# A change to a kernel

A Trainium2 kernel in Tile. Each change is traced through the code before it is run; then its result is given, and at the end why.

## The inputs

From the reference program:

~~~python
D_MODEL = 2048
BATCH = 1
SEQ = 256
DEPTH = 1
NSA_HEADS = 16
NSA_KV_GROUPS = 4
NSA_HEAD_DIM = 128
CMP_BLOCK = 32
CMP_STRIDE = 16
SLC_BLOCK = 64
SLC_TOP_N = 16
WINDOW = 512
WIN_Q_BLOCK = 128
SLC_Q_CHUNK = 32
RET_HEADS = 8
RET_KEY_DIM = 128
RET_VAL_DIM = 256
RET_CHUNK = 128
D_FF = 5632
N_ADA = 9
EPS = 1e-6
SEL_FORCE = 1e4
NSA_WIDTH = NSA_HEADS * NSA_HEAD_DIM
KV_WIDTH = NSA_KV_GROUPS * NSA_HEAD_DIM
RET_QK_WIDTH = RET_HEADS * RET_KEY_DIM
RET_V_WIDTH = RET_HEADS * RET_VAL_DIM
IN_SPLITS = (NSA_WIDTH, 6 * KV_WIDTH, 3 * NSA_HEADS, RET_QK_WIDTH, RET_QK_WIDTH, RET_V_WIDTH, RET_V_WIDTH, D_MODEL, D_MODEL)
N_IN = sum(IN_SPLITS)
kernel_name = 'hybrid_nsa_retention_macaron'
_drawn_inputs = setup_inputs
def setup_inputs(seed: int = 0) -> dict:
    key = jax.random.key(seed)
    ks = jax.random.split(key, 20)
    f32 = jnp.float32
    dh = NSA_HEAD_DIM
    def nrm(k, shape, fan_in):
        return jax.random.normal(k, shape, f32) * (fan_in ** -0.5)
    return {
        'x': jax.random.normal(ks[0], (BATCH, SEQ, D_MODEL), f32),
        'c': jax.random.normal(ks[1], (BATCH, D_MODEL), f32),
        'w_ada': 0.5 * nrm(ks[2], (DEPTH, D_MODEL, N_ADA * D_MODEL), D_MODEL),
        'b_ada': 0.01 * jax.random.normal(ks[3], (DEPTH, N_ADA * D_MODEL), f32),
        'g_norm': 1.0 + 0.02 * jax.random.normal(ks[4], (DEPTH, 3, D_MODEL), f32),
        'w_ffn_gate': nrm(ks[5], (DEPTH, 2, D_MODEL, D_FF), D_MODEL),
        'w_ffn_up': nrm(ks[6], (DEPTH, 2, D_MODEL, D_FF), D_MODEL),
        'w_ffn_down': nrm(ks[7], (DEPTH, 2, D_FF, D_MODEL), D_FF),
        'w_in': nrm(ks[8], (DEPTH, D_MODEL, N_IN), D_MODEL),
        'g_qk': 1.0 + 0.02 * jax.random.normal(ks[9], (DEPTH, 4, dh), f32),
        'cmp_pos': 0.02 * jax.random.normal(ks[10], (DEPTH, 2, CMP_BLOCK, dh), f32),
        'cmp_w1': nrm(ks[11], (DEPTH, 2, CMP_BLOCK * dh, dh), CMP_BLOCK * dh),
        'cmp_b1': 0.01 * jax.random.normal(ks[12], (DEPTH, 2, dh), f32),
        'cmp_w2': nrm(ks[13], (DEPTH, 2, dh, dh), dh),
        'ret_gn_gain': 1.0 + 0.02 * jax.random.normal(ks[14], (DEPTH, RET_HEADS, RET_VAL_DIM), f32),
        'w_proj_nsa': nrm(ks[15], (DEPTH, NSA_WIDTH, D_MODEL), NSA_WIDTH),
        'w_proj_ret': nrm(ks[16], (DEPTH, RET_V_WIDTH, D_MODEL), RET_V_WIDTH),
        'w_out': nrm(ks[17], (DEPTH, D_MODEL, D_MODEL), D_MODEL),
    }
def setup_inputs(seed=0):
    import zlib
    import numpy as np
    out = dict(_drawn_inputs(seed))
    spreads = {}
    factors = {'b_ada': 6.18,
     'g_norm': 8.0,
     'g_qk': 8.0,
     'cmp_pos': 8.0,
     'cmp_b1': 8.0,
     'ret_gn_gain': 8.0}
    for name, (base, spread) in spreads.items():
        noise = np.random.default_rng([zlib.crc32(name.encode()), seed]).standard_normal(out[name].shape)
        drawn = base * np.exp(spread * noise) if base else spread * noise
        out[name] = __import__('jax').numpy.asarray(drawn.astype(out[name].dtype))
    for name, factor in factors.items():
        out[name] = (out[name] * factor).astype(out[name].dtype)
    return out
~~~

## The kernel

This version passes the check below. Parts that the changes do not touch are left out, as marked.

~~~python
import math
from collections import deque
from contextlib import ExitStack
import numpy as np
import concourse.bass as bass
import concourse.tile as tile
from concourse import mybir
from concourse._compat import with_exitstack
F32 = mybir.dt.float32
F32R = mybir.dt.float32r
AF = mybir.ActivationFunctionType
ALU = mybir.AluOpType
AX = mybir.AxisListType
PSUM = bass.MemoryType.PSUM
P = 128
D = 2048
KT = D // P
S = 256
DFF = 5632
NCH = 512
EPS = 1e-6
TINY = float(np.finfo(np.float32).tiny)
HEADS, GROUPS, DH = 16, 4, 128
NCMP = (S - 32) // 16 + 1
RH, DK, DV = 8, 128, 256
O_KV, O_GL = 2048, 5120
O_QR, O_KR, O_VR, O_GR, O_GA, O_GB = 5168, 6192, 7216, 9264, 11312, 13360
RAW, PREP = 6, 3
SLOPES = [2.0 ** (-8.0 * (i + 1) / HEADS) for i in range(HEADS)]
C_ID, C_D, C_BC, C_MC, C_END = 0, 128, 384, 384 + 2 * HEADS * NCMP, 384 + 2 * HEADS * NCMP + 2 * NCMP
def constants():
    k = np.zeros((P, C_END), np.float64)
    k[:, C_ID:C_ID + P] = np.eye(P)
    q, j = np.arange(P)[:, None], np.arange(S)[None, :]
    dist = P + q - j
    k[:, C_D:C_D + S] = np.where(dist >= 0, dist, 1e32)
    t = np.arange(S).reshape(2, P).T[:, :, None]
    start = 16 * np.arange(NCMP)[None, None, :]
    valid = start + 31 <= t
    sl = np.array(SLOPES)[None, None, :, None]
    bias = -sl * (t - (start + 15.5))[:, :, None, :]
    k[:, C_BC:C_MC] = np.where(valid[:, :, None, :], bias, -1e30).reshape(P, -1)
    k[:, C_MC:C_END] = valid.reshape(P, -1)
    lg = np.log1p(-np.exp2(-5.0 - np.arange(RH)))
    diff = np.arange(S)[None, :] - np.arange(P)[:, None]
    dec = np.where(diff[:, None, :] >= 0, np.exp(lg[None, :, None] * np.maximum(diff, 0)[:, None, :]), 0.0)
    return k.astype(np.float32), (dec * DK ** -0.5).astype(np.float32)
@with_exitstack
def block_kernel(ctx: ExitStack, tc: tile.TileContext, I, konst, decay, out):
    nc = tc.nc
    x_d = I["x"][0]
    ctx.enter_context(tc.manual_schedule())
    cp = ctx.enter_context(tc.tile_pool(name="cp", bufs=1))
    wp = ctx.enter_context(tc.tile_pool(name="wp", bufs=PREP))
    ap_ = ctx.enter_context(tc.tile_pool(name="ap", bufs=9))
    tp = ctx.enter_context(tc.tile_pool(name="tp", bufs=2))
    sp = ctx.enter_context(tc.tile_pool(name="sp", bufs=3))
    pp = ctx.enter_context(tc.tile_pool(name="pp", bufs=4, space=PSUM))
    def act_hi(dt=F32R):
        return ap_.tile([P, 4, S], dt, tag="ahi", name="ahi")
    def act_lo(dt=F32R):
        return ap_.tile([P, 4, S], dt, tag="alo", name="alo")
    def t4(shape=(P, 2, NCH)):
        return tp.tile(list(shape), F32, tag="t4", name="t4", bufs=8)
    def t2(shape=(P, NCH)):
        return tp.tile(list(shape), F32, tag="t2", name="t2", bufs=6)
    def small(n, tag):
        return sp.tile([P, n], F32, tag=tag, name=tag)
    def mx(shape=(P, NCH)):
        return pp.tile(list(shape), F32, tag="mx", name="mx")
    def accb():
        return pp.tile([P, NCH], F32, tag="acc", name="accb")
    items, micro = [], deque()
    def weights(src, nk, n, fn):
        items.append(("w", src, nk, n, fn))
    def push(*fns):
        micro.extend(fns)
    def drain():
        while micro:
            f = micro.popleft()
            if f:
                f()
    def split(raw_ap, hi_ap, lo_ap):
        nc.scalar.activation(hi_ap, raw_ap, AF.Copy)
        nc.vector.tensor_tensor(lo_ap, raw_ap, hi_ap.bitcast(F32), op=ALU.subtract)
    def run():
        stream = [it for it in items if it[0] in "wa"]
        raws, split_, st = {}, {}, {"dma": 0, "prep": 0, "w": 0}
        def dma():
            i = st["dma"]
            _, src, nk, n, _ = stream[i]
            raw = wp.tile([P, 2 * NCH], F32, tag="raw", name="raw", bufs=RAW)
# ... lines 93 to 102 left out
        def prep():
            i = st["prep"]
            kind, _, nk, n, fn = stream[i]
            raw = raws.pop(i)
            if kind == "w":
                hi = wp.tile([P, 2 * NCH], F32R, tag="whi", name="whi")
                lo = wp.tile([P, 2 * NCH], F32R, tag="wlo", name="wlo")
                split(raw[:, :nk * n], hi[:, :nk * n], lo[:, :nk * n])
                split_[i] = (hi[:, :nk * n].rearrange("p (a n) -> p a n", a=nk),
                             lo[:, :nk * n].rearrange("p (a n) -> p a n", a=nk))
                st["w"] += 1
            else:
                fn(raw[:, :nk * n].rearrange("p (a n) -> p a n", a=nk))
            st["prep"] += 1
            if st["dma"] < len(stream):
                dma()
        for _ in range(RAW):
            dma()
        at, nw = 0, 0
        for it in items:
            if it[0] == "do":
                it[1]()
                continue
            while st["prep"] < len(stream) and (st["prep"] <= at or st["w"] < nw + PREP):
                if stream[st["prep"]][0] == "w" and st["w"] >= nw + PREP:
                    break
                prep()
            if it[0] == "w":
                it[4](*split_.pop(at))
                nw += 1
                if micro:
                    f = micro.popleft()
                    if f:
                        f()
            at += 1
        drain()
    def rows(src, kt, nk, c0, n):
        return src[kt * P:(kt + nk) * P, c0:c0 + n].rearrange("(a p) n -> p a n", p=P)
    def unit(ps, act, kts, nk, n, K, hi, lo):
        for a in range(nk):
            kt = kts + a
            for t in range(2):
                xh, xl = act(kt, t)
                o = ps[t][:, :n]
                nc.tensor.matmul(o, xh, hi[:, a, :], start=kt == 0, stop=False)
                nc.tensor.matmul(o, xh, lo[:, a, :], start=False, stop=False)
                nc.tensor.matmul(o, xl, hi[:, a, :], start=False, stop=kt == K - 1)
    def chunk(act, src, K, n, done, nk=2, banks=accb):
        ps = []
        def step(kt):
            def f(hi, lo):
                if kt == 0:
                    for _ in range(2):
                        ps.append(banks())
                unit(ps, act, kt, nk, n, K, hi, lo)
                if kt + nk == K:
                    done(ps)
            return f
        return [("w", src(kt, nk), nk, n, step(kt)) for kt in range(0, K, nk)]
    def acts(his, los):
        def f(kt, t):
            return his[kt // 4][:, kt % 4, t * P:(t + 1) * P], los[kt // 4][:, kt % 4, t * P:(t + 1) * P]
        return f
    kc = cp.tile([P, C_END], F32, name="kc")
    nc.sync.dma_start(kc, konst)
    ident = kc[:, C_ID:C_ID + P]
    dist = kc[:, C_D:C_D + S]
    bias_c = kc[:, C_BC:C_MC].rearrange("p (t h c) -> p t h c", t=2, h=HEADS)
    mask_c = kc[:, C_MC:C_END].rearrange("p (t c) -> p t c", t=2)
    r1 = t2([P, P])
    r2 = t2([P, P])
    nc.sync.dma_start(r1[0:16], I["c"].rearrange("b (k p) -> (b k) p", p=P))
    x = cp.tile([P, 2, D], F32, name="x")
    for t in range(2):
        nc.sync.dma_start(x[:, t], x_d[t * P:(t + 1) * P, :])
    nc.sync.dma_start(r1[16:64], I["g_norm"][0].rearrange("i (k p) -> (i k) p", p=P))
    nc.sync.dma_start(r1[64:128], I["cmp_pos"][0].rearrange("i j p -> (i j) p"))
    b_rows = I["b_ada"].rearrange("b (i k p) -> (b i k) p", k=KT, p=P)
    nc.vector.memset(r2, 0.0)
    for i in range(3):
        nc.sync.dma_start(r2[32 * i:32 * i + 32], b_rows[48 * i:48 * i + 32])
    nc.sync.dma_start(r2[96:100], I["g_qk"][0])
    nc.sync.dma_start(r2[100:102], I["cmp_b1"][0])
    nc.sync.dma_start(r2[102:118], I["ret_gn_gain"][0].rearrange("h (a p) -> (h a) p", p=P))
    w2 = cp.tile([P, 2, DH], F32, name="w2")
    nc.sync.dma_start(w2, I["cmp_w2"][0].rearrange("i e f -> e i f"))
    ones = cp.tile([P, P], F32, name="ones")
    nc.vector.memset(ones, 1.0)
    mhalf = cp.tile([P, 8], F32, name="mhalf")
    nc.vector.memset(mhalf, -0.5)
    cols = cp.tile([P, 2 * P], F32, name="cols")
    for i, r in enumerate((r1, r2)):
        ps = mx([P, P])
        nc.tensor.transpose(ps, r, ident)
        nc.vector.tensor_copy(cols[:, i * P:(i + 1) * P], ps)
    cond = cp.tile([P, KT], F32, name="cond")
    nc.scalar.activation(cond, cols[:, 0:16], AF.Silu)
    g_norm = cols[:, 16:64].rearrange("p (i k) -> p i k", i=3)
    pos = cols[:, 64:128].rearrange("p (i j) -> p i j", i=2)
    b_col = cols[:, 128:224].rearrange("p (i k) -> p i k", i=6)
    g_qk = cols[:, 224:228]
    b1 = cols[:, 228:230]
    gain = cols[:, 230:246]
    gq = cp.tile([P, 1], F32, name="gq")
    nc.vector.tensor_scalar(gq, g_qk[:, 0:1], DH ** -0.5, None, op0=ALU.mult)
    mod = cp.tile([P, 2, KT], F32, name="mod")
    gates = cp.tile([P, 2, 48], F32, name="gates")
    ss = cp.tile([P, 2, 4], F32, name="ss")
    gt = cp.tile([P, D], F32, name="gt")
    def rsqrt_mean(o, ssq, n):
        w = o.shape[-1]
        nc.gpsimd.tensor_scalar(o, ssq, 1.0 / n, EPS, op0=ALU.mult, op1=ALU.add)
        nc.gpsimd.tensor_tensor(o, o, mhalf[:, :w], op=ALU.pow)
    def ada(i, n, done):
        box = []
        def step(kt):
            def f(raw):
                if kt == 0:
                    box.append(cp.tile([P, NCH], F32, tag="aacc", name="aacc", bufs=2))
                for a in range(2):
                    k = cond[:, kt + a:kt + a + 1]
                    if kt + a == 0:
                        nc.vector.tensor_scalar(box[0], raw[:, a], k, None, op0=ALU.mult)
                    else:
                        nc.vector.scalar_tensor_tensor(box[0], raw[:, a], k, box[0], op0=ALU.mult, op1=ALU.add)
            return f
        its = [("a", rows(I["w_ada"][0], kt, 2, i * D + n * NCH, NCH), 2, NCH, step(kt)) for kt in range(0, KT, 2)]
        return its + [("do", lambda: done(box[0]))]
    def ada_cols(i, n):
        lay, scale = divmod(i, 3)
        def done(acc):
            ps = mx([P, NCH])
            for k in range(4):
                nc.tensor.matmul(ps[:, k:k + 1], acc[:, k * P:(k + 1) * P], ones[:, 0:1], start=True, stop=True)
            o = mod[:, scale, 4 * n:4 * n + 4]
            nc.vector.tensor_tensor(o, ps[:, 0:4], b_col[:, 2 * lay + scale, 4 * n:4 * n + 4], op=ALU.add)
            if scale:
                nc.vector.scalar_tensor_tensor(o, o, 1.0, g_norm[:, lay, 4 * n:4 * n + 4], op0=ALU.add, op1=ALU.mult)
        return ada(i, n, done)
    def ada_gate(i, n, factor):
        br = []
        def load():
            br.append(t2([P, NCH]))
            c0 = i * D + n * NCH
            nc.sync.dma_start(br[0][0:1, :], I["b_ada"][0:1, c0:c0 + NCH])
        def done(acc):
            ps = mx()
            nc.tensor.matmul(ps, ones, acc, start=True, stop=False)
            nc.tensor.matmul(ps, ones[0:1, :], br[0][0:1, :], start=False, stop=True)
            nc.scalar.activation(gt[:, n * NCH:(n + 1) * NCH], ps, AF.Copy, scale=factor)
        return [("do", load)] + ada(i, n, done)
    def interleave(main, fill, units):
        o, k, w = [], 0, 0
        nf = sum(f[0] == "a" for f in fill)
        given = 0
        for it in main:
            o.append(it)
            if it[0] == "w":
                w += 1
                while k < len(fill) and (given < nf * w / units or fill[k][0] == "do"):
                    given += fill[k][0] == "a"
                    o.append(fill[k])
                    k += 1
        return o + fill[k:]
    def square(t, n):
        j = t2()
        nc.scalar.activation(j, x[:, t, n * NCH:(n + 1) * NCH], AF.Square, accum_out=ss[:, t, n:n + 1])
    def rstd_x():
        r = small(2, "rx")
        nc.vector.tensor_reduce(r, ss, axis=AX.X, op=ALU.add)
        rsqrt_mean(r, r, D)
        return r
    def modulate(src, n, lay, his, los):
        h32 = t4([P, 4, S])
        for k in range(4):
            kt = 4 * n + k
            nc.vector.tensor_scalar(h32[:, k], src(k), mod[:, 1, kt:kt + 1], mod[:, 0, kt:kt + 1],
                                    op0=ALU.mult, op1=ALU.add)
        hi = act_hi()
        lo = act_lo()
        split(h32, hi, lo)
        his.append(hi)
        los.append(lo)
    def x_transposed(r, n):
        xs = t4()
        for t in range(2):
            nc.vector.tensor_scalar(xs[:, t], x[:, t, n * NCH:(n + 1) * NCH], r[:, t:t + 1], None, op0=ALU.mult)
        return to_banks(lambda t, k: xs[:, t, k * P:(k + 1) * P])
    def to_banks(src):
        banks = []
        for b in range(2):
            ps = mx([P, 2, S])
            for a in range(2):
                for t in range(2):
                    nc.tensor.transpose(ps[:, a, t * P:(t + 1) * P], src(t, 2 * b + a), ident)
            banks.append(ps)
        return banks
    def norm(lay, his, los):
        r = rstd_x()
        for n in range(4):
            banks = x_transposed(r, n)
            modulate(lambda k: banks[k // 2][:, k % 2], n, lay, his, los)
    def split_banks(banks, hi, lo, scale=None):
        for b, ps in enumerate(banks):
            h = hi[:, 2 * b:2 * b + 2]
            nc.scalar.activation(h, ps, AF.Copy)
            nc.vector.tensor_tensor(lo[:, 2 * b:2 * b + 2], ps, h.bitcast(F32), op=ALU.subtract)
    def add_x(ps, n, last):
        for t in range(2):
            y = t2()
            nc.vector.tensor_tensor(y, ps[t], gt[:, n * NCH:(n + 1) * NCH], op=ALU.mult)
            xs = x[:, t, n * NCH:(n + 1) * NCH]
            nc.gpsimd.tensor_tensor(xs, xs, y, op=ALU.add)
            if last:
                last(t, n)
    def ffn(l, his, los, last, first=None):
        act = acts(his, los)
        wg, wu, wd = (I[k][0, l] for k in ("w_ffn_gate", "w_ffn_up", "w_ffn_down"))
        sg, shi, slo = {}, {}, {}
        def src(w, c):
            return lambda kt, nk: rows(w, kt, nk, c * NCH, NCH)
        def gate_done(c):
            def f(ps):
                sg[c] = t4()
                for t in range(2):
                    nc.scalar.activation(sg[c][:, t], ps[t], AF.Silu)
            return f
        def up_done(c):
            def f(ps):
                g = sg.pop(c)
                for t in range(2):
                    nc.vector.tensor_tensor(g[:, t], ps[t], g[:, t], op=ALU.mult)
                def tr():
                    shi[c] = act_hi()
                    slo[c] = act_lo()
                    banks = to_banks(lambda t, k: g[:, t, k * P:(k + 1) * P])
                    split_banks(banks, shi[c], slo[c])
                push(None, tr)
            return f
        def pair(c):
            g = [] if first and c < 1 else chunk(act, src(wg, c), KT, NCH, gate_done(c))
            u = chunk(act, src(wu, c), KT, NCH, up_done(c))
            return g, u
        its = []
        groups = ((0, 1, 2, 3), (4, 5, 6, 7), (8, 9, 10))
        if first:
            g0 = chunk(act, src(wg, 0), KT, NCH, gate_done(0))
            u0 = chunk(act, src(wu, 0), KT, NCH, up_done(0))
            g1 = chunk(act, src(wg, 1), KT, NCH, gate_done(1), banks=mx)
            for j in range(4):
                its += first(j)
                for q in (g0, u0, g1):
                    its += q[2 * j:2 * j + 2]
        for gi, group in enumerate(groups):
            for c in group:
                if not (first and c < 2):
                    its += chunk(act, src(wg, c), KT, NCH, gate_done(c))
                if not (first and c < 1):
                    its += chunk(act, src(wu, c), KT, NCH, up_done(c))
            for n in range(4):
                def dact(kt, t, group=group):
                    c = group[kt // 4]
                    return (shi[c][:, kt % 4, t * P:(t + 1) * P], slo[c][:, kt % 4, t * P:(t + 1) * P])
                def ddone(ps, n=n, fin=last if gi == 2 else None):
                    add_x(ps, n, fin)
                k0 = group[0] * 4
                its += chunk(dact, lambda kt, nk, k0=k0, n=n: rows(wd, k0 + kt, nk, n * NCH, NCH),
                             4 * len(group), NCH, ddone)
        return its
    for t in range(2):
        for n in range(4):
            square(t, n)
    xT = cp.tile([P, KT, S], F32, tag="big", name="xT")
    r = rstd_x()
    for n in range(4):
        banks = x_transposed(r, n)
        for b in range(2):
            nc.scalar.activation(xT[:, 4 * n + 2 * b:4 * n + 2 * b + 2], banks[b], AF.Copy)
    h1, l1 = [], []
    def first(j):
        def mk():
            modulate(lambda k: xT[:, 4 * j + k], j, 0, h1, l1)
        return ada_cols(1, j) + ada_cols(0, j) + [("do", mk)]
    f1 = ffn(0, h1, l1, square, first)
    head, w = [], 0
    while w < 24:
        head.append(f1.pop(0))
        w += head[-1][0] == "w"
    items.extend(head)
    fill = [it for n in range(4) for it in ada_gate(2, n, 0.5)]
    body = f1[:48 + 8]
    items.extend(interleave(f1[:40], fill, 40))
    fill = [it for i in (3, 4) for n in range(4) for it in ada_cols(i, n)]
    items.extend(interleave(f1[40:], fill, len(f1) - 44))
    u_hi, u_lo = [], []
    w1 = [[], []]
    for i in range(2):
        def ld(i=i):
            for b in range(4):
                w = act_hi(F32) if i == 0 else act_lo(F32)
                w = w.rearrange("p a s -> p (a s)").rearrange("p (j e) -> p j e", e=DH)
                nc.sync.dma_start(w, I["cmp_w1"][0, i, b * 8 * P:(b + 1) * 8 * P, :].rearrange("(j p) e -> p j e", p=P))
                w1[i].append(w)
        at = len(items) - 10 - 8 * i
        items.insert(at, ("do", ld))
    items.append(("do", lambda: (drain(), norm(1, u_hi, u_lo))))
    u = acts(u_hi, u_lo)
    win = I["w_in"][0]
    mix = []
    def in_chunk(c0, n, done, nk=2):
        return chunk(u, lambda kt, k: rows(win, kt, k, c0, n), KT, n, done, nk)
    def seg_chunk(c0, width, s, g, n, done):
        def src(kt, nk):
            v = win[kt * P:(kt + nk) * P, c0:c0 + width * s].rearrange("(a p) (s w) -> p a s w", p=P, s=s)
            return v[:, :, :, g * n:(g + 1) * n]
        return chunk(u, src, KT, s * n, done)
    def evac(ps, func=AF.Copy):
        o = t4()
        for t in range(2):
            nc.scalar.activation(o[:, t], ps[t], func)
        return o
    kcT = cp.tile([P, GROUPS * NCMP], F32, name="kcT")
    vc = cp.tile([P, GROUPS, DH], F32, name="vc")
    def compress(i):
        def done(ps):
            z = evac(ps)
            box = {}
            def tr():
                zT = t4([P, 4, S])
                banks = to_banks(lambda t, k: z[:, t, k * P:(k + 1) * P])
                for b in range(2):
                    nc.vector.tensor_copy(zT[:, 2 * b:2 * b + 2], banks[b])
                zp = []
                for h in range(2):
                    zz = t4([P, GROUPS, NCMP, 16])
                    src = bass.AP(tensor=zT.tensor, offset=zT.offset + 16 * h,
                                  ap=[list(zT.ap[0]), [S, GROUPS], [16, NCMP], [1, 16]])
                    pb = pos[:, i, 16 * h:16 * h + 16][:, None, None, :].to_broadcast([P, GROUPS, NCMP, 16])
                    nc.vector.tensor_tensor(zz, src, pb, op=ALU.add)
                    zp.append(zz)
                box["zp"] = zp
            def first_layer(b):
                def f():
                    if b == 0:
                        box["ps"] = mx()
                    for jj in range(8):
                        j = 8 * b + jj
                        nc.tensor.matmul(box["ps"][:, :60], w1[i][b][:, jj, :],
                                         box["zp"][j // 16][:, :, :, j % 16], start=j == 0, stop=j == 31)
                    if b == 3:
                        g = small(60, "g60")
                        nc.scalar.activation(g, box["ps"][:, :60], AF.Gelu_apprx_tanh, bias=b1[:, i:i + 1])
                        box["g"] = g
                return f
            def second_layer():
                g = box["g"]
                ps2 = mx()
                if i == 1:
                    for k in range(GROUPS):
                        nc.tensor.matmul(ps2[0:NCMP, k * DH:(k + 1) * DH], g[:, k * NCMP:(k + 1) * NCMP],
                                         w2[:, 1, :], start=True, stop=True)
                    nc.vector.tensor_copy(vc[0:NCMP], ps2[0:NCMP, :].rearrange("p (g d) -> p g d", g=GROUPS))
                    return
                nc.tensor.matmul(ps2[0:60, :DH], g, w2[:, 0, :], start=True, stop=True)
                kn = t2([P, DH])
                junk = t2([P, DH])
                sc = small(1, "s1")
                nc.vector.tensor_copy(kn[0:60], ps2[0:60, :DH])
                nc.vector.scalar_tensor_tensor(junk[0:60], kn[0:60], 1.0, kn[0:60], op0=ALU.mult, op1=ALU.mult,
                                               accum_out=sc[0:60])
                nc.gpsimd.tensor_scalar(sc[0:60], sc[0:60], 1.0 / DH, EPS, op0=ALU.mult, op1=ALU.add)
                nc.gpsimd.tensor_tensor(sc[0:60], sc[0:60], mhalf[0:60, 0:1], op=ALU.pow)
                nc.vector.tensor_scalar(kn[0:60], kn[0:60], sc[0:60], None, op0=ALU.mult)
                box["kn"] = kn
            def to_kcT():
                ps3 = mx()
                nc.tensor.transpose(ps3[:, :60], box["kn"][0:60, :], ident[0:60, 0:60])
                nc.vector.tensor_scalar(kcT, ps3[:, :60], g_qk[:, 1:2], None, op0=ALU.mult)
            push(tr, None, *[first_layer(b) for b in range(4)], None, second_layer)
            if i == 0:
                push(None, to_kcT)
        return done
    def gl_done(ps):
        for t in range(2):
            nc.scalar.activation(gates[:, t], ps[t][:, :48], AF.Sigmoid)
    mix += in_chunk(O_KV, NCH, compress(0))
    mix += in_chunk(O_KV + NCH, NCH, compress(1))
    mix += in_chunk(O_GL, 48, gl_done, nk=16)
    o_hi, o_lo = [], []
    def normed(src, n):
        sc = small(8, "s8")
        junk = t2([P, DH])
        for i, s in enumerate(src):
            nc.vector.scalar_tensor_tensor(junk, s, 1.0, s, op0=ALU.mult, op1=ALU.mult, accum_out=sc[:, i:i + 1])
        rsqrt_mean(sc[:, :n], sc[:, :n], DH)
        return sc
    def attention(g):
        box = {}
        B3 = [P, 4, DH]
        def kv_done(ps):
            kv = evac(ps)
            box["kv"] = kv
            for t in range(2):
                ks = [kv[:, t, s * DH:(s + 1) * DH] for s in (0, 2)]
                sc = normed(ks, 2)
                for i, k in enumerate(ks):
                    nc.gpsimd.tensor_scalar(k, k, sc[:, i:i + 1], None, op0=ALU.mult)
        def q_done(ps):
            q = evac(ps)
# ... lines 512 to 526 left out
        def q_tr():
            qT = t4([P, 4, S])
            banks = to_banks(lambda t, k: box["q"][:, t, k * DH:(k + 1) * DH])
            for b in range(2):
                nc.vector.tensor_scalar(qT[:, 2 * b:2 * b + 2], banks[b], gq, None, op0=ALU.mult)
            box["qT"] = qT
        def weigh(p, sums, gate, n):
            nc.gpsimd.tensor_scalar(sums, sums, TINY, None, op0=ALU.max)
            nc.vector.reciprocal(sums, sums)
            nc.gpsimd.tensor_tensor(sums, sums, gate, op=ALU.mult)
# ... lines 537 to 562 left out
        def c_tr():
# ... lines 564 to 570 left out
            box["pcT"] = pT
        def scores(br, t):
            def f():
                n = P * (t + 1)
# ... lines 575 to 596 left out
            return f
        def p_tr(br, t):
            def f():
                s = box["p", br, t]
                for j in range(t + 1):
                    ps = mx([P, 4, P])
                    for h in range(4):
                        nc.tensor.transpose(ps[:, h], s[:, h, j * P:(j + 1) * P], ident)
                    pT = t2([P, 4, P])
                    if j:
                        nc.vector.tensor_copy(pT, ps)
                    else:
                        nc.scalar.activation(pT, ps, AF.Copy)
                    box["pT", br, t, j] = pT
            return f
        def pv(t, brs, cmp_):
            def f():
                start = ("o", t) not in box
                if start:
                    box["o", t] = mx()
                ps = box["o", t]
                for br in brs:
                    for j in range(t + 1):
                        nc.tensor.matmul(ps, box["kv"][:, j, (2 * br + 1) * DH:(2 * br + 2) * DH],
                                         box["pT", br, t, j].rearrange("p h q -> p (h q)"), start=start, stop=False)
                        start = False
                if cmp_:
                    nc.tensor.matmul(ps, vc[0:NCMP, g, :], box["pcT"][0:NCMP, t], start=False, stop=True)
                    if t:
                        o_hi.append(act_hi())
                        o_lo.append(act_lo())
                    hi = o_hi[g][:, :, t * P:(t + 1) * P]
                    lo = o_lo[g][:, :, t * P:(t + 1) * P]
                    pq = ps.rearrange("p (h q) -> p h q", h=4)
                    nc.scalar.activation(hi, pq, AF.Copy)
                    nc.vector.tensor_tensor(lo, pq, hi.bitcast(F32), op=ALU.subtract)
# ... lines 633 to 641 left out
    def retention(qd):
        box = {}
        def qk_done(ps):
# ... lines 645 to 647 left out
            box["dec"] = dec
            def tr():
                qkT = t4([P, 4, S])
                banks = to_banks(lambda t, k: qk[:, t, k * P:(k + 1) * P])
                for b in range(2):
                    nc.vector.tensor_copy(qkT[:, 2 * b:2 * b + 2], banks[b])
                box["qkT"] = qkT
            push(None, tr, None, scores(0), scores(1))
        def v_done(ps):
            box["v"] = evac(ps)
        def g_done(ps):
            box["g"] = evac(ps, AF.Silu)
            push(None, y(0), y(1), None, y_tr(0), y_tr(1))
        def scores(h):
            def f():
                qkT, dec = box["qkT"], box["dec"]
                ps = mx()
                nc.tensor.matmul(ps[:, :S], qkT[:, 2 + h, :P], qkT[:, h, :], start=True, stop=True)
                nc.tensor.matmul(ps[:, S:S + P], qkT[:, 2 + h, P:], qkT[:, h, P:], start=True, stop=True)
                sT = t2([P, S + P])
                nc.vector.tensor_tensor(sT[:, :S], ps[:, :S], dec[:, h, :], op=ALU.mult)
                nc.vector.tensor_tensor(sT[:, S:], ps[:, S:S + P], dec[:, h, :P], op=ALU.mult)
                box["s", h] = sT
            return f
        def y(h):
            def f():
                sT, v, G = box["s", h], box["v"], box["g"]
                vh = slice(h * DV, (h + 1) * DV)
                ps = mx([P, 2, DV])
                nc.tensor.matmul(ps[:, 0], sT[:, :P], v[:, 0, vh], start=True, stop=True)
                nc.tensor.matmul(ps[:, 1], sT[:, P:S], v[:, 0, vh], start=True, stop=False)
                nc.tensor.matmul(ps[:, 1], sT[:, S:], v[:, 1, vh], start=False, stop=True)
                st = sp.tile([P, 2, 6], F32, name="bst")
                mv = sp.tile([P, 2, 2], F32, name="bmv")
                rs = small(2, "rs")
                for t in range(2):
                    nc.vector.bn_stats(st[:, t], ps[:, t])
                    nc.vector.bn_aggr(mv[:, t], st[:, t])
                nc.gpsimd.tensor_scalar(rs, mv[:, :, 1], EPS, None, op0=ALU.add)
                nc.gpsimd.tensor_tensor(rs, rs, mhalf[:, :2], op=ALU.pow)
                yn = t2([P, 2, DV])
                for t in range(2):
                    nc.vector.tensor_scalar(yn[:, t], ps[:, t], mv[:, t, 0:1], rs[:, t:t + 1],
                                            op0=ALU.subtract, op1=ALU.mult)
                nc.gpsimd.tensor_tensor(yn, yn, G[:, :, vh], op=ALU.mult)
                box["y", h] = yn
            return f
        def y_tr(h):
            def f():
                yn = box["y", h]
                if h == 0:
                    r_hi.append(act_hi())
                    r_lo.append(act_lo())
                ps = mx([P, 2, S])
                for a in range(2):
                    for t in range(2):
                        nc.tensor.transpose(ps[:, a, t * P:(t + 1) * P], yn[:, t, a * P:(a + 1) * P], ident)
                for a in range(2):
                    kt = 4 * qd + 2 * h + a
                    gc = gain[:, kt:kt + 1]
                    hi, lo = r_hi[qd][:, 2 * h + a], r_lo[qd][:, 2 * h + a]
                    nc.scalar.activation(hi, ps[:, a], AF.Copy, scale=gc)
                    nc.vector.scalar_tensor_tensor(lo, ps[:, a], gc, hi.bitcast(F32), op0=ALU.mult, op1=ALU.subtract)
# ... lines 711 to 715 left out
    A = []
    def proj(w, act, n, done):
        return chunk(act, lambda kt, nk: rows(w, kt, nk, n * NCH, NCH), KT, NCH, done)
    def a_done(n):
        def f(ps):
            if not A:
                A.append(cp.tile([P, 2, D], F32, tag="big", name="A"))
            for t in range(2):
                nc.scalar.activation(A[0][:, t, n * NCH:(n + 1) * NCH], ps[t], AF.Copy)
        return f
    def ga_done(n):
        def f(ps):
            g = evac(ps, AF.Sigmoid)
            a = A[0][:, :, n * NCH:(n + 1) * NCH]
            nc.gpsimd.tensor_tensor(a, a, g, op=ALU.mult)
        return f
    m_hi, m_lo, sgb = [], [], {}
    def gb_done(n):
        def f(ps):
            sgb[n] = evac(ps, AF.Sigmoid)
        return f
    def merge(n):
        def f():
            m_hi.append(act_hi())
            m_lo.append(act_lo())
            banks = to_banks(lambda t, k: A[0][:, t, n * NCH + k * P:n * NCH + (k + 1) * P])
            split_banks(banks, m_hi[n], m_lo[n])
        return f
    def b_done(n):
        def f(ps):
            g = sgb.pop(n)
            a = A[0][:, :, n * NCH:(n + 1) * NCH]
            for t in range(2):
                nc.vector.tensor_tensor(g[:, t], ps[t], g[:, t], op=ALU.mult)
            nc.gpsimd.tensor_tensor(a, a, g, op=ALU.add)
            if n == 0:
                push(None, None, merge(0))
        return f
    for n in range(4):
        mix += proj(I["w_proj_nsa"][0], acts(o_hi, o_lo), n, a_done(n))
    mix += retention(1) + retention(2) + retention(3)
    for n in range(4):
        mix += in_chunk(O_GA + n * NCH, NCH, ga_done(n))
    for n in range(4):
        mix += in_chunk(O_GB + n * NCH, NCH, gb_done(n))
        if n == 3:
            mix.append(("do", lambda: push(merge(1), None, merge(2))))
        mix += proj(I["w_proj_ret"][0], acts(r_hi, r_lo), n, b_done(n))
    mix.append(("do", lambda: push(merge(3))))
    for n in range(4):
        mix += proj(I["w_out"][0], acts(m_hi, m_lo), n, lambda ps, n=n: add_x(ps, n, square))
    fill = [it for n in range(4) for it in ada_gate(5, n, 1.0)]
    fill += [it for i in (6, 7) for n in range(4) for it in ada_cols(i, n)]
    items.extend(interleave(mix, fill, 250))
    h3, l3 = [], []
    items.append(("do", lambda: (drain(), norm(2, h3, l3))))
    def store(t, n):
        nc.sync.dma_start(out[0, t * P:(t + 1) * P, n * NCH:(n + 1) * NCH], x[:, t, n * NCH:(n + 1) * NCH])
    f3 = ffn(1, h3, l3, store)
    fill = [it for n in range(4) for it in ada_gate(8, n, 0.5)]
    items.extend(interleave(f3, fill, 50))
    run()
_INS = ["x", "c", "w_ada", "b_ada", "g_norm", "w_ffn_gate", "w_ffn_up", "w_ffn_down", "w_in", "g_qk", "cmp_pos",
        "cmp_w1", "cmp_b1", "cmp_w2", "ret_gn_gain", "w_proj_nsa", "w_proj_ret", "w_out"]
def kernel(**inputs):
    import concourse.bacc as bacc
    from concourse.bass_utils import run_bass_kernel_spmd
    nc = bacc.Bacc("TRN2", target_bir_lowering=False, num_devices=1, dynamic_dma_scratch_size=1024)
    arrays, aps = {}, {}
    for name in _INS:
        a = np.ascontiguousarray(inputs[name])
        arrays[f"in_{name}_dram"] = a
        aps[name] = nc.dram_tensor(f"in_{name}_dram", a.shape, mybir.dt.from_np(a.dtype), kind="ExternalInput").ap()
    consts = []
    for name, a in zip(("const_dram", "decay_dram"), constants()):
        arrays[name] = a
        consts.append(nc.dram_tensor(name, a.shape, F32, kind="ExternalInput").ap())
    out = nc.dram_tensor("out_0_dram", (1, S, D), F32, kind="ExternalOutput").ap()
# ... lines 794 to 798 left out
~~~

## The check

Each version is built for the chip and then run in the instruction-level simulator with its race detector on. The run must end, and the outputs must be finite and agree with the reference within bounds. A version can fail by a data race, a semaphore race, a deadlock, NaN or inf, wrong values, a read of memory that it has not written, or a refusal by the build. The simulator fills memory that was never written with NaN and refuses most reads of bytes that still belong to an earlier tile. Tile gives a tile its slot at its first write; tiles of one tag take their slots in the order in which the code first writes them, while other ready work may be reordered; a deadlock over slots is found when the kernel is built.

## Change 1, to the kernel above

~~~diff
--- before.py
+++ after.py
@@ -25,7 +25,7 @@
 RH, DK, DV = 8, 128, 256
 O_KV, O_GL = 2048, 5120
 O_QR, O_KR, O_VR, O_GR, O_GA, O_GB = 5168, 6192, 7216, 9264, 11312, 13360
-RAW, PREP = 6, 3
+RAW, PREP, AHEAD = 6, 3, 6
 SLOPES = [2.0 ** (-8.0 * (i + 1) / HEADS) for i in range(HEADS)]
 C_ID, C_D, C_BC, C_MC, C_END = 0, 128, 384, 384 + 2 * HEADS * NCMP, 384 + 2 * HEADS * NCMP + 2 * NCMP
 def constants():
@@ -62,8 +62,8 @@
         return ap_.tile([P, 4, S], dt, tag="alo", name="alo")
     def t4(shape=(P, 2, NCH)):
         return tp.tile(list(shape), F32, tag="t4", name="t4", bufs=8)
-    def t2(shape=(P, NCH)):
-        return tp.tile(list(shape), F32, tag="t2", name="t2", bufs=6)
+    def t2(shape=(P, NCH), dt=F32):
+        return tp.tile(list(shape), dt, tag="t2", name="t2", bufs=6)
     def small(n, tag):
         return sp.tile([P, n], F32, tag=tag, name=tag)
     def mx(shape=(P, NCH)):
@@ -123,7 +123,7 @@
             if it[0] == "do":
                 it[1]()
                 continue
-            while st["prep"] < len(stream) and (st["prep"] <= at or st["w"] < nw + PREP):
+            while st["prep"] < len(stream) and st["prep"] <= at + AHEAD:
                 if stream[st["prep"]][0] == "w" and st["w"] >= nw + PREP:
                     break
                 prep()
@@ -164,39 +164,48 @@
             return his[kt // 4][:, kt % 4, t * P:(t + 1) * P], los[kt // 4][:, kt % 4, t * P:(t + 1) * P]
         return f
     kc = cp.tile([P, C_END], F32, name="kc")
-    nc.sync.dma_start(kc, konst)
+    nc.sync.dma_start(kc[:, C_ID:C_D], konst[:, C_ID:C_D])
     ident = kc[:, C_ID:C_ID + P]
     dist = kc[:, C_D:C_D + S]
     bias_c = kc[:, C_BC:C_MC].rearrange("p (t h c) -> p t h c", t=2, h=HEADS)
     mask_c = kc[:, C_MC:C_END].rearrange("p (t c) -> p t c", t=2)
-    r1 = t2([P, P])
-    r2 = t2([P, P])
-    nc.sync.dma_start(r1[0:16], I["c"].rearrange("b (k p) -> (b k) p", p=P))
-    x = cp.tile([P, 2, D], F32, name="x")
-    for t in range(2):
-        nc.sync.dma_start(x[:, t], x_d[t * P:(t + 1) * P, :])
-    nc.sync.dma_start(r1[16:64], I["g_norm"][0].rearrange("i (k p) -> (i k) p", p=P))
-    nc.sync.dma_start(r1[64:128], I["cmp_pos"][0].rearrange("i j p -> (i j) p"))
-    b_rows = I["b_ada"].rearrange("b (i k p) -> (b i k) p", k=KT, p=P)
-    nc.vector.memset(r2, 0.0)
-    for i in range(3):
-        nc.sync.dma_start(r2[32 * i:32 * i + 32], b_rows[48 * i:48 * i + 32])
-    nc.sync.dma_start(r2[96:100], I["g_qk"][0])
-    nc.sync.dma_start(r2[100:102], I["cmp_b1"][0])
-    nc.sync.dma_start(r2[102:118], I["ret_gn_gain"][0].rearrange("h (a p) -> (h a) p", p=P))
-    w2 = cp.tile([P, 2, DH], F32, name="w2")
-    nc.sync.dma_start(w2, I["cmp_w2"][0].rearrange("i e f -> e i f"))
     ones = cp.tile([P, P], F32, name="ones")
     nc.vector.memset(ones, 1.0)
+    ones_r = cp.tile([P, P], F32R, name="ones_r")
+    nc.scalar.activation(ones_r, ones, AF.Copy)
     mhalf = cp.tile([P, 8], F32, name="mhalf")
     nc.vector.memset(mhalf, -0.5)
     cols = cp.tile([P, 2 * P], F32, name="cols")
-    for i, r in enumerate((r1, r2)):
-        ps = mx([P, P])
-        nc.tensor.transpose(ps, r, ident)
-        nc.vector.tensor_copy(cols[:, i * P:(i + 1) * P], ps)
     cond = cp.tile([P, KT], F32, name="cond")
-    nc.scalar.activation(cond, cols[:, 0:16], AF.Silu)
+    x = cp.tile([P, 2, D], F32, name="x")
+    w2 = cp.tile([P, 2, DH], F32, name="w2")
+    r0 = t2([P, P])
+    nc.sync.dma_start(r0[0:16], I["c"].rearrange("b (k p) -> (b k) p", p=P))
+    ps0 = mx([P, P])
+    nc.tensor.transpose(ps0[:, 0:16], r0[0:16], ident[0:16, 0:16])
+    nc.scalar.activation(cond, ps0[:, 0:16], AF.Silu)
+    def load_small():
+        for t in range(2):
+            nc.sync.dma_start(x[:, t], x_d[t * P:(t + 1) * P, :])
+        r1 = t2([P, P])
+        r2 = t2([P, P])
+        nc.vector.memset(r1[0:32], 0.0)
+        nc.sync.dma_start(r1[16:64], I["g_norm"][0].rearrange("i (k p) -> (i k) p", p=P))
+        nc.sync.dma_start(r1[64:128], I["cmp_pos"][0].rearrange("i j p -> (i j) p"))
+        b_rows = I["b_ada"].rearrange("b (i k p) -> (b i k) p", k=KT, p=P)
+        nc.vector.memset(r2[96:128], 0.0)
+        for i in range(3):
+            nc.sync.dma_start(r2[32 * i:32 * i + 32], b_rows[48 * i:48 * i + 32])
+        nc.sync.dma_start(r2[96:100], I["g_qk"][0])
+        nc.sync.dma_start(r2[100:102], I["cmp_b1"][0])
+        nc.sync.dma_start(r2[102:118], I["ret_gn_gain"][0].rearrange("h (a p) -> (h a) p", p=P))
+        nc.sync.dma_start(kc[:, C_D:], konst[:, C_D:])
+        nc.sync.dma_start(w2, I["cmp_w2"][0].rearrange("i e f -> e i f"))
+        for i, r in enumerate((r1, r2)):
+            ps = mx([P, P])
+            nc.tensor.transpose(ps, r, ident)
+            nc.vector.tensor_copy(cols[:, i * P:(i + 1) * P], ps)
+        nc.vector.tensor_scalar(gq, g_qk[:, 0:1], DH ** -0.5, None, op0=ALU.mult)
     g_norm = cols[:, 16:64].rearrange("p (i k) -> p i k", i=3)
     pos = cols[:, 64:128].rearrange("p (i j) -> p i j", i=2)
     b_col = cols[:, 128:224].rearrange("p (i k) -> p i k", i=6)
@@ -204,7 +213,6 @@
     b1 = cols[:, 228:230]
     gain = cols[:, 230:246]
     gq = cp.tile([P, 1], F32, name="gq")
-    nc.vector.tensor_scalar(gq, g_qk[:, 0:1], DH ** -0.5, None, op0=ALU.mult)
     mod = cp.tile([P, 2, KT], F32, name="mod")
     gates = cp.tile([P, 2, 48], F32, name="gates")
     ss = cp.tile([P, 2, 4], F32, name="ss")
@@ -231,14 +239,25 @@
     def ada_cols(i, n):
         lay, scale = divmod(i, 3)
         def done(acc):
-            ps = mx([P, NCH])
+            ps = over_partitions(acc)
+            o4 = small(4, "o4")
+            junk = t2([P, P])
             for k in range(4):
-                nc.tensor.matmul(ps[:, k:k + 1], acc[:, k * P:(k + 1) * P], ones[:, 0:1], start=True, stop=True)
+                nc.vector.scalar_tensor_tensor(junk, ps[:, k * P:(k + 1) * P], 1.0, ident, op0=ALU.mult, op1=ALU.mult,
+                                               accum_out=o4[:, k:k + 1])
             o = mod[:, scale, 4 * n:4 * n + 4]
-            nc.vector.tensor_tensor(o, ps[:, 0:4], b_col[:, 2 * lay + scale, 4 * n:4 * n + 4], op=ALU.add)
+            nc.vector.tensor_tensor(o, o4, b_col[:, 2 * lay + scale, 4 * n:4 * n + 4], op=ALU.add)
             if scale:
                 nc.vector.scalar_tensor_tensor(o, o, 1.0, g_norm[:, lay, 4 * n:4 * n + 4], op0=ALU.add, op1=ALU.mult)
         return ada(i, n, done)
+    def over_partitions(acc):
+        hi = t2(dt=F32R)
+        lo = t2(dt=F32R)
+        split(acc, hi, lo)
+        ps = mx()
+        nc.tensor.matmul(ps, ones_r, hi, start=True, stop=False)
+        nc.tensor.matmul(ps, ones_r, lo, start=False, stop=True)
+        return ps
     def ada_gate(i, n, factor):
         br = []
         def load():
@@ -246,9 +265,8 @@
             c0 = i * D + n * NCH
             nc.sync.dma_start(br[0][0:1, :], I["b_ada"][0:1, c0:c0 + NCH])
         def done(acc):
-            ps = mx()
-            nc.tensor.matmul(ps, ones, acc, start=True, stop=False)
-            nc.tensor.matmul(ps, ones[0:1, :], br[0][0:1, :], start=False, stop=True)
+            nc.vector.tensor_tensor(acc[0:1], acc[0:1], br[0][0:1], op=ALU.add)
+            ps = over_partitions(acc)
             nc.scalar.activation(gt[:, n * NCH:(n + 1) * NCH], ps, AF.Copy, scale=factor)
         return [("do", load)] + ada(i, n, done)
     def interleave(main, fill, units):
@@ -272,22 +290,6 @@
         nc.vector.tensor_reduce(r, ss, axis=AX.X, op=ALU.add)
         rsqrt_mean(r, r, D)
         return r
-    def modulate(src, n, lay, his, los):
-        h32 = t4([P, 4, S])
-        for k in range(4):
-            kt = 4 * n + k
-            nc.vector.tensor_scalar(h32[:, k], src(k), mod[:, 1, kt:kt + 1], mod[:, 0, kt:kt + 1],
-                                    op0=ALU.mult, op1=ALU.add)
-        hi = act_hi()
-        lo = act_lo()
-        split(h32, hi, lo)
-        his.append(hi)
-        los.append(lo)
-    def x_transposed(r, n):
-        xs = t4()
-        for t in range(2):
-            nc.vector.tensor_scalar(xs[:, t], x[:, t, n * NCH:(n + 1) * NCH], r[:, t:t + 1], None, op0=ALU.mult)
-        return to_banks(lambda t, k: xs[:, t, k * P:(k + 1) * P])
     def to_banks(src):
         banks = []
         for b in range(2):
@@ -297,11 +299,34 @@
                     nc.tensor.transpose(ps[:, a, t * P:(t + 1) * P], src(t, 2 * b + a), ident)
             banks.append(ps)
         return banks
-    def norm(lay, his, los):
+    def x_scaled(n):
+        o = t4([P, 4, S])
+        banks = to_banks(lambda t, k: x[:, t, n * NCH + k * P:n * NCH + (k + 1) * P])
+        for k in range(4):
+            nc.vector.tensor_scalar(o[:, k], banks[k // 2][:, k % 2], mod[:, 1, 4 * n + k:4 * n + k + 1], None, op0=ALU.mult)
+        return o
+    def rstd_rows():
         r = rstd_x()
+        dg = t2([P, 2, P])
+        for t in range(2):
+            nc.vector.tensor_scalar(dg[:, t], ident, r[:, t:t + 1], None, op0=ALU.mult)
+        ps = mx([P, 2, S])
+        nc.tensor.matmul(ps[:, 0], ones, dg.rearrange("p t s -> p (t s)"), start=True, stop=True)
+        return ps[:, 0]
+    def norm(xa, his, los):
+        xa.append(x_scaled(3))
+        r = rstd_rows()
         for n in range(4):
-            banks = x_transposed(r, n)
-            modulate(lambda k: banks[k // 2][:, k % 2], n, lay, his, los)
+            h = xa[n]
+            for b in range(2):
+                hb = h[:, 2 * b:2 * b + 2]
+                nc.vector.tensor_tensor(hb, hb, r[:, None, :].to_broadcast([P, 2, S]), op=ALU.mult)
+            his.append(act_hi())
+            los.append(act_lo())
+            for k in range(4):
+                b = mod[:, 0, 4 * n + k:4 * n + k + 1]
+                nc.scalar.activation(his[n][:, k], h[:, k], AF.Identity, bias=b)
+                nc.vector.scalar_tensor_tensor(los[n][:, k], h[:, k], b, his[n][:, k].bitcast(F32), op0=ALU.add, op1=ALU.subtract)
     def split_banks(banks, hi, lo, scale=None):
         for b, ps in enumerate(banks):
             h = hi[:, 2 * b:2 * b + 2]
@@ -312,7 +337,7 @@
             y = t2()
             nc.vector.tensor_tensor(y, ps[t], gt[:, n * NCH:(n + 1) * NCH], op=ALU.mult)
             xs = x[:, t, n * NCH:(n + 1) * NCH]
-            nc.gpsimd.tensor_tensor(xs, xs, y, op=ALU.add)
+            (nc.vector if last and n == 3 else nc.gpsimd).tensor_tensor(xs, xs, y, op=ALU.add)
             if last:
                 last(t, n)
     def ffn(l, his, los, last, first=None):
@@ -339,20 +364,16 @@
                     split_banks(banks, shi[c], slo[c])
                 push(None, tr)
             return f
-        def pair(c):
-            g = [] if first and c < 1 else chunk(act, src(wg, c), KT, NCH, gate_done(c))
-            u = chunk(act, src(wu, c), KT, NCH, up_done(c))
-            return g, u
         its = []
         groups = ((0, 1, 2, 3), (4, 5, 6, 7), (8, 9, 10))
         if first:
             g0 = chunk(act, src(wg, 0), KT, NCH, gate_done(0))
             u0 = chunk(act, src(wu, 0), KT, NCH, up_done(0))
             g1 = chunk(act, src(wg, 1), KT, NCH, gate_done(1), banks=mx)
+            its += first(0)
             for j in range(4):
-                its += first(j)
-                for q in (g0, u0, g1):
-                    its += q[2 * j:2 * j + 2]
+                w = [it for q in (g0, u0, g1) for it in q[2 * j:2 * j + 2]]
+                its += interleave(w, first(j + 1), 6) if j < 3 else w
         for gi, group in enumerate(groups):
             for c in group:
                 if not (first and c < 2):
@@ -369,28 +390,49 @@
                 its += chunk(dact, lambda kt, nk, k0=k0, n=n: rows(wd, k0 + kt, nk, n * NCH, NCH),
                              4 * len(group), NCH, ddone)
         return its
-    for t in range(2):
+    xT = cp.tile([P, KT, S], F32, tag="big", name="xT")
+    def x_normed():
+        load_small()
+        for t in range(2):
+            for n in range(4):
+                square(t, n)
+        r = rstd_x()
         for n in range(4):
-            square(t, n)
-    xT = cp.tile([P, KT, S], F32, tag="big", name="xT")
-    r = rstd_x()
-    for n in range(4):
-        banks = x_transposed(r, n)
-        for b in range(2):
-            nc.scalar.activation(xT[:, 4 * n + 2 * b:4 * n + 2 * b + 2], banks[b], AF.Copy)
+            xs = t4()
+            for t in range(2):
+                nc.vector.tensor_scalar(xs[:, t], x[:, t, n * NCH:(n + 1) * NCH], r[:, t:t + 1], None, op0=ALU.mult)
+            banks = to_banks(lambda t, k: xs[:, t, k * P:(k + 1) * P])
+            for b in range(2):
+                nc.scalar.activation(xT[:, 4 * n + 2 * b:4 * n + 2 * b + 2], banks[b], AF.Copy)
     h1, l1 = [], []
     def first(j):
         def mk():
-            modulate(lambda k: xT[:, 4 * j + k], j, 0, h1, l1)
-        return ada_cols(1, j) + ada_cols(0, j) + [("do", mk)]
-    f1 = ffn(0, h1, l1, square, first)
+            h32 = t4([P, 4, S])
+            for k in range(4):
+                kt = 4 * j + k
+                nc.vector.tensor_scalar(h32[:, k], xT[:, kt], mod[:, 1, kt:kt + 1], mod[:, 0, kt:kt + 1],
+                                        op0=ALU.mult, op1=ALU.add)
+            h1.append(act_hi())
+            l1.append(act_lo())
+            split(h32, h1[j], l1[j])
+        o = ada_cols(1, j) + ada_cols(0, j) + [("do", mk)]
+        if j == 0:
+            o.insert(3, ("do", x_normed))
+        return o
+    def squared(xa):
+        def f(t, n):
+            square(t, n)
+            if t == 1 and n < 3:
+                push(None, lambda: xa.append(x_scaled(n)))
+        return f
+    xa2, xa3 = [], []
+    f1 = ffn(0, h1, l1, squared(xa2), first)
     head, w = [], 0
     while w < 24:
         head.append(f1.pop(0))
         w += head[-1][0] == "w"
     items.extend(head)
     fill = [it for n in range(4) for it in ada_gate(2, n, 0.5)]
-    body = f1[:48 + 8]
     items.extend(interleave(f1[:40], fill, 40))
     fill = [it for i in (3, 4) for n in range(4) for it in ada_cols(i, n)]
     items.extend(interleave(f1[40:], fill, len(f1) - 44))
@@ -405,7 +447,7 @@
                 w1[i].append(w)
         at = len(items) - 10 - 8 * i
         items.insert(at, ("do", ld))
-    items.append(("do", lambda: (drain(), norm(1, u_hi, u_lo))))
+    items.append(("do", lambda: (drain(), norm(xa2, u_hi, u_lo))))
     u = acts(u_hi, u_lo)
     win = I["w_in"][0]
     mix = []
@@ -482,12 +524,25 @@
             if i == 0:
                 push(None, to_kcT)
         return done
-    def gl_done(ps):
-        for t in range(2):
-            nc.scalar.activation(gates[:, t], ps[t][:, :48], AF.Sigmoid)
+    def gate_logits(hi, lo):
+        ps = mx([P, 2, S])
+        o = ps[0:48, 0]
+        for kt in range(KT):
+            xh, xl = u_hi[kt // 4][:, kt % 4], u_lo[kt // 4][:, kt % 4]
+            nc.tensor.matmul(o, hi[:, kt], xh, start=kt == 0, stop=False)
+            nc.tensor.matmul(o, hi[:, kt], xl, start=False, stop=False)
+            nc.tensor.matmul(o, lo[:, kt], xh, start=False, stop=kt == KT - 1)
+        gT = t2([P, S])
+        nc.scalar.activation(gT[0:48], o, AF.Sigmoid)
+        def tr():
+            ps = mx()
+            for t in range(2):
+                nc.tensor.transpose(ps[:, 48 * t:48 * t + 48], gT[0:48, t * P:(t + 1) * P], ident[0:48, 0:48])
+            nc.vector.tensor_copy(gates, ps[:, :96].rearrange("p (t c) -> p t c", t=2))
+        push(tr)
     mix += in_chunk(O_KV, NCH, compress(0))
     mix += in_chunk(O_KV + NCH, NCH, compress(1))
-    mix += in_chunk(O_GL, 48, gl_done, nk=16)
+    mix.append(("w", rows(win, 0, KT, O_GL, 48), KT, 48, gate_logits))
     o_hi, o_lo = [], []
     def normed(src, n):
         sc = small(8, "s8")
@@ -763,12 +818,12 @@
         mix += proj(I["w_proj_ret"][0], acts(r_hi, r_lo), n, b_done(n))
     mix.append(("do", lambda: push(merge(3))))
     for n in range(4):
-        mix += proj(I["w_out"][0], acts(m_hi, m_lo), n, lambda ps, n=n: add_x(ps, n, square))
+        mix += proj(I["w_out"][0], acts(m_hi, m_lo), n, lambda ps, n=n: add_x(ps, n, squared(xa3)))
     fill = [it for n in range(4) for it in ada_gate(5, n, 1.0)]
     fill += [it for i in (6, 7) for n in range(4) for it in ada_cols(i, n)]
     items.extend(interleave(mix, fill, 250))
     h3, l3 = [], []
-    items.append(("do", lambda: (drain(), norm(2, h3, l3))))
+    items.append(("do", lambda: (drain(), norm(xa3, h3, l3))))
     def store(t, n):
         nc.sync.dma_start(out[0, t * P:(t + 1) * P, n * NCH:(n + 1) * NCH], x[:, t, n * NCH:(n + 1) * NCH])
     f3 = ffn(1, h3, l3, store)
~~~

### Trace

1. Diff in order.
   - `AHEAD = 6` bounds the prep window.
   - `t2` gains a dtype.
   - Setup is split: `kc` arrives by two DMAs, `ones_r` is new (F32R), `r0`/`ps0` feed `cond`, and `load_small` takes the rest, `gq` included.
   - `ada_cols.done` uses `over_partitions`, `o4` and `junk` (t2). `ada_gate.done` adds `br` into `acc`.
   - `modulate`/`x_transposed` give way to `x_scaled`, `rstd_rows` and a new `norm` (tags t4, t2, mx).
   - `add_x` uses DVE for n == 3 when `last` is set.
   - `ffn` interleaves `first(j + 1)`. `x_normed` is inserted at index 3. `squared` pushes `x_scaled`.
   - `gate_logits` replaces `gl_done`.

2. Prep loop. At at=0 it preps stream 0..6. Can the `break` starve a needed item? Before item `at`, all earlier "w" items are consumed, so prepped w equals `nw` when prep reaches `at`, and `nw >= nw + 3` is false. Outstanding w stays at most 3, equal to the slots of `whi`/`wlo`. Each prep pops one raw before `dma()` makes another, so `raw` stays at 6.

3. `aacc` has 2 slots. At at=7, preps reach 13 (second ada). The first ada's `done` follows item 7 directly. The third ada begins at index 16, prepped at at=10, when only the second is still live. In `interleave` a "do" follows its last "a" in the same while loop. Two slots suffice.

4. Startup reads. `ident` comes from `kc[:, C_ID:C_D]`, bytes 0..511. `r0[0:16]` is loaded, the transpose gives [128,16] in `ps0[:, 0:16]`, and Silu reads just that. Ada steps running before `load_small` read only `cond`, `raw` and their own accumulator. The first `done` reads `b_col` and `g_norm` after eight "a" items, while `x_normed` sits after three. `gq` is bound before `run()`.

5. Is `r1` or `r2` partly unwritten? `r1`: memset 0:32, DMAs 16:64 and 64:128, all 128 rows. `r2`: DMAs 0:96, memset 96:128, then 96:118. The overlaps are writes to one tile, which Tile orders. `dist`, bias and mask bytes come with `kc[:, C_D:]`, long before attention.

6. `over_partitions`. `hi` and `lo` are [P,512] F32R, written by ACT and DVE in `split`; `ones_r` is written by ACT as F32R. Output is one 2 KiB bank, start=True then stop=True. Every row holds column sums; multiplying block k by `ident` and summing leaves, at partition p, the sum of column kP+p, which the old matmul gave. The DVE op has one PSUM input, `ps`, and SBUF `ident`, both from partition 0. `o4` columns 0..3 are all written before the read.

7. `ada_gate`: bias is added into partition 0 of `acc` only, so the sum over partitions includes it once; `scale=factor` covers both as before. Values agree.

8. `x_scaled` timing: is `mod[:, 1]` current? First FFN: 264 w, 24 in the head, 240 left, 200 in the second interleave, units 196, 64 "a". The last group's four chunks have 6 items each. n=0 completes at w=182 and its step runs at 183: given about 60, needed 32+8=40. n=1 at 189: 62 against 48. n=2 at 195: 64 against 56. n=3 runs in `norm`, after everything. Layer 0's `mod` was last read by the `mk` items in the head. For `xa3` the fill of 96 ends at w=248. Printed chunks alone after attention (projections, gates, three retentions, `w_out`) put `w_out` at the end of a mix of over 300 w, so layer 2's scale is ready. The columns are right.

9. Does `x` change after `x_scaled(n)`? It is pushed at t == 1, after both halves of chunk n were added; chunk n is not written again in that stage. `n` is a parameter of `f`, so the lambda binds it. FIFO plus `drain()` gives order 0,1,2, then 3 in `norm`.

10. `norm` algebra. `dg[:, t]` is diag(r_t); ones times it puts r[s,t] in every row of 256 columns. h = (x^T · scale) · rstd, hi = h+b rounded, lo = (h+b) − hi: the same function as before. In `tensor_tensor`, `hb` is SBUF and `r` PSUM, one PSUM input. Live mx: `r` plus none of the released transposes. Live t4: four `xa`, out of 8; the FFN's `sg` tiles are already popped.

11. mx in the head: `g1` holds two, `over_partitions` one, a later `tr` two after that bank is released; peak four of four. In u0/g1 at j=3, `tr` runs between the two g1 items: 2+2=4, as the old order already had.

12. `gate_logits`. `hi[:, kt]` is [128,48], `xh` is [128,256], output `ps[0:48, 0]` is [48,256], 1 KiB in one bank, one group from kt=0 to 15. `raw` holds 16·48=768 of 1024. `gT[0:48]` is written whole; the transposes give [128,48] at columns 0 and 48, read as 96 columns. No accumulation crosses them.

13. Are `gates` read before the pushed `tr`? Nine entries remain after this item with `tr` last, so at the next chunk's done it is still queued. `weigh` needs score sums, which need `box["qT"]` from `q_tr`. The lines that push `q_tr` are left out; `q_tr` has the form of a queued step, and FIFO would put it behind `tr`.

14. t2 slots: six, and each ada done now wants two more at once, `hi` and `lo`. Retention holds s0 and s1 between steps; even if the unseen `dec` were t2, 3+hi+lo is 5. Attention: one branch has 1+2=3 `pT`; with hi, lo that is 5. If both branches' tiles were held together, the old kernel's `br` would already have made a seventh. Five held at an ada done, br apart, would break the new version. The push order is left out, so this stays open. `gT` is live about ten items.

15. Space. Seen: t4 32768, t2 12288, ahi/alo 73728, raw 24576, whi/wlo 24576, sum 167936. The cp tiles printed come to about 54200, small tags about 1440, in all about 223.6 kB of 229376 before scratch. Growth is `ones_r` 512 and `o4` about 96. Unseen tiles prevent a total; growth of about 0.6 kB is small.

16. DMA queue: could the x loads behind raw DMAs cycle? Those raws wait on ada steps, which besides `raw` and their own accumulator need only `cond`, fed by `r0` and `ident` queued earlier. No cycle. The new DVE `add_x` at n=3 writes tracked tiles.

17. Weighing. Values, first writes and bank use close on printed lines. The riskiest new access is the early read of `mod[:, 1]` in `x_scaled`, closed by the fill count of step 8. What remains is t2 pressure in attention (a build deadlock) and, less, space. Neither follows from printed lines, so a pass is forecast.

Verdict before the run: it passes the check (chance of passing: 79 in 100).

### Result

The version passed the check.

## Why change 1 passed

A near version deadlocked:

~~~text
DeadlockException: Deadlock detected!
Tile aacc_184 (needed by I-185, InstTensorScalarPtr from kernel.py::233) is waiting for a slot of tag 'aacc' (without tag= or offset=, a tile's tag is its name) of pool 'cp' (bufs=2); all of that tag's slots are held by aacc_112, aacc_145.
Tile raw_187 (needed by I-188, InstDMACopy from kernel.py::101) is waiting for a slot of tag 'raw' (without tag= or offset=, a tile's tag is its name) of pool 'wp' (bufs=6); all of that tag's slots are held by raw_160, raw_164, raw_168, raw_172, raw_176, raw_182.
If the tiles on a line above must be live at the same time, raise bufs= for their tag or give some of them another tag.
[cut]
~~~

From that version to this one:

~~~diff
--- before.py
+++ after.py
@@ -26,5 +26,5 @@
 O_KV, O_GL = 2048, 5120
 O_QR, O_KR, O_VR, O_GR, O_GA, O_GB = 5168, 6192, 7216, 9264, 11312, 13360
-RAW, PREP = 6, 3
+RAW, PREP, AHEAD = 6, 3, 6
 SLOPES = [2.0 ** (-8.0 * (i + 1) / HEADS) for i in range(HEADS)]
 C_ID, C_D, C_BC, C_MC, C_END = 0, 128, 384, 384 + 2 * HEADS * NCMP, 384 + 2 * HEADS * NCMP + 2 * NCMP
@@ -124,5 +124,5 @@
                 it[1]()
                 continue
-            while st["prep"] < len(stream) and (st["prep"] <= at or st["w"] < nw + PREP):
+            while st["prep"] < len(stream) and st["prep"] <= at + AHEAD:
                 if stream[st["prep"]][0] == "w" and st["w"] >= nw + PREP:
                     break
~~~

The easiest place to break is the accumulator in `ada`: tag "aacc", `bufs=2`. `prep()` writes a stream item's tile ahead of its turn, while `done(box[0])` runs as a "do" item in the walk.

`its += interleave(w, first(j + 1), 6)` puts the first weight item at stream index 16 and starts the third ada at 17. The near version kept `st["prep"] <= at or st["w"] < nw + PREP`. At `at` = 0 the count of prepared weights is 0, then 1, so the loop runs through 0 to 16 and into 17. No "do" has run by then, so two accumulators still await their readers. The message says this: `aacc_184` waits while `aacc_112` and `aacc_145` hold the slots, and `raw_187` waits behind them. That these are the third, first and second adas is likely, by order.

`st["prep"] <= at + AHEAD` prevents it. An ada has eight items, so the next ada but one starts at least nine after the first one's last item (ten here, with the weight item at 16), and preparation reaches only six ahead. Index 17 is reached at `at` = 11, after the first `done`, which follows item 7.

The kernel before the change was protected by six unbroken weight items between `first(j)` blocks, more than `PREP`.

The deciding rule is that a tile waits for a slot of its tag and that, under `manual_schedule`, its waiting first write holds up everything written after it on its engine. The wait for a slot comes from the message.

On a chip. No chip run of this version is shown, and a pass in the simulator leaves that open.

The trace in hindsight. The forecast was right, and step 3 decided it by tracing the two slots against the window. It has one false detail: "The third ada begins at index 16, prepped at at=10". Index 16 is the first weight item; the third ada begins at 17, prepared at `at` = 11. The conclusion stands.

Step 15's "about 54200" for the printed cp tiles recounts to 54636 bytes.

Step 8's mix "of over 300 w" needs the attention and retention chunk lists, partly left out; the printed ones give 177. Steps 13 and 14 also rested on left-out lines. The pass settles the doubts over t2 slots, space and the order of `gates`, in the build and simulator only. Step 17 ranked the `mod` read as riskiest, while the near version's run points to "aacc".

To carry over. When, under `manual_schedule`, items that write a tile ahead of their turn are interleaved with others, count how far preparation can run before the "do" item that releases the tile, and compare that with the tag's slots; a bound that counts only weight items does not limit the other kind where fewer than `PREP` weight items stand between.
